# A change to a kernel

A Trainium2 kernel in raw Bass. Each change is traced through the code before it is run; then its result is given, and at the end why.

## The inputs

From the reference program:

~~~python
D_MODEL = 1024
BATCH = 1
SEQ = 2048
DEPTH = 1
GRID_W = 64
Q_BLOCK = 128
ROPE_THETA = 10000.0
EPS = 1e-6
D_MIX = D_MODEL
A_HEAD_DIM = 64
A_WIDTH = D_MIX // 2
A_HEADS = A_WIDTH // A_HEAD_DIM
A_KV_HEADS = 2
B_WIDTH = D_MIX - A_WIDTH
B_V_HEAD_DIM = 128
B_HEADS = B_WIDTH // B_V_HEAD_DIM
B_NOPE_DIM = 64
B_ROPE_DIM = 32
B_QK_DIM = B_NOPE_DIM + B_ROPE_DIM
B_Q_RANK = 384
B_KV_RANK = 256
_SIZES = (
    A_WIDTH,
    A_KV_HEADS * A_HEAD_DIM,
    A_KV_HEADS * A_HEAD_DIM,
    A_WIDTH,
    B_Q_RANK,
    B_KV_RANK,
    B_ROPE_DIM,
    B_WIDTH,
)
N_IN = int(sum(_SIZES))
_SPLITS = tuple(int(v) for v in np.cumsum(_SIZES)[:-1])
kernel_name = "hybrid_gqa_mla_parallel_groups"
_drawn_inputs = setup_inputs
def setup_inputs(seed: int = 0) -> dict:
    key = jax.random.key(seed)
    ks = jax.random.split(key, 16)
    f32 = jnp.float32
    def w(k, shape, fan_in):
        return jax.random.normal(k, shape, f32) * (fan_in ** -0.5)
    def gain(k, shape):
        return 1.0 + 0.02 * jax.random.normal(k, shape, f32)
    return {
        "x": jax.random.normal(ks[0], (BATCH, SEQ, D_MODEL), f32),
        "norm_in": gain(ks[1], (DEPTH, D_MODEL)),
        "w_in": w(ks[2], (DEPTH, D_MODEL, N_IN), D_MODEL),
        "a_q_norm": gain(ks[3], (DEPTH, A_HEAD_DIM)),
        "a_k_norm": gain(ks[4], (DEPTH, A_HEAD_DIM)),
        "b_cq_norm": gain(ks[5], (DEPTH, B_Q_RANK)),
        "b_ckv_norm": gain(ks[6], (DEPTH, B_KV_RANK)),
        "w_uq": w(ks[7], (DEPTH, B_Q_RANK, B_HEADS * B_QK_DIM), B_Q_RANK),
        "w_ukv": w(ks[8], (DEPTH, B_KV_RANK, B_HEADS * (B_NOPE_DIM + B_V_HEAD_DIM)), B_KV_RANK),
        "b_q_norm": gain(ks[9], (DEPTH, B_QK_DIM)),
        "b_k_norm": gain(ks[10], (DEPTH, B_QK_DIM)),
        "w_out": w(ks[11], (DEPTH, D_MIX, D_MODEL), D_MIX),
    }
def setup_inputs(seed=0):
    import zlib
    import numpy as np
    out = dict(_drawn_inputs(seed))
    spreads = {}
    factors = {'norm_in': 8.0,
     'a_q_norm': 8.0,
     'a_k_norm': 8.0,
     'b_cq_norm': 8.0,
     'b_ckv_norm': 8.0,
     'b_q_norm': 8.0,
     'b_k_norm': 8.0}
    for name, (base, spread) in spreads.items():
        noise = np.random.default_rng([zlib.crc32(name.encode()), seed]).standard_normal(out[name].shape)
        drawn = base * np.exp(spread * noise) if base else spread * noise
        out[name] = __import__('jax').numpy.asarray(drawn.astype(out[name].dtype))
    for name, factor in factors.items():
        out[name] = (out[name] * factor).astype(out[name].dtype)
    return out
~~~

## The kernel

This version passes the check below. Parts that the changes do not touch are left out, as marked.

~~~python
from contextlib import ExitStack
import numpy as np
import concourse.bass as bass
from concourse import mybir
F32 = mybir.dt.float32
F16 = mybir.dt.float16
ALU = mybir.AluOpType
ACT = mybir.ActivationFunctionType
AX = mybir.AxisListType.X
P = 128
SEQ, D = 2048, 1024
EPS = 1e-6
GRID_W, THETA = 64, 10000.0
HA, GA, DA = 8, 2, 64
HB, NOPE, ROPE, DVB = 4, 64, 32, 128
DB = NOPE + ROPE
RQ, RKV = 384, 256
NIN = 2464
KT = D // P
TILES = SEQ // P
PAIRS = TILES // 2
QB = 512
# ... lines 23 to 28 left out
PROJ = {"cq": (1280, 384), "ckv": (1664, 288), "aq": (0, 512), "akv": (512, 256), "ag": (768, 512), "bg": (1952, 512)}
PORDER = ["cq", "ckv", "aq", "akv", "ag", "bg"]
def rope_tables():
    rows = SEQ // GRID_W
    row = np.repeat(np.arange(rows, dtype=np.float32), GRID_W)
    col = np.tile(np.arange(GRID_W, dtype=np.float32), rows)
    out = []
    for dim in (DA, ROPE):
        half = dim // 2
        inv = (1.0 / (np.float32(THETA) ** (np.arange(0, half, 2, dtype=np.float32) / np.float32(half)))).astype(np.float32)
        ar, ac = row[:, None] * inv[None, :], col[:, None] * inv[None, :]
        out.append(np.concatenate([np.cos(ar), np.cos(ar), np.cos(ac), np.cos(ac)], 1))
        out.append(np.concatenate([-np.sin(ar), np.sin(ar), -np.sin(ac), np.sin(ac)], 1))
    return np.concatenate(out, 1).astype(np.float32)
class Early:
    def __init__(self, region):
        part = lambda n, w: region[:, n:n + w]
        self.raw = region.bitcast(F32).rearrange("p (s c) -> p s c", s=2)
        self.ka_hl = [part(g * SEQ, SEQ) for g in range(GA)]
# ... lines 48 to 54 stand in the diff
        sem = lambda n: ctx.enter_context(nc.semaphore("p1_" + n))
        w_hi = sb("w_hi", [P, KT, NIN], F16)
        w_lo = sb("w_lo", [P, KT, NIN], F16)
        w_raw = early.raw
# ... lines 59 to 62 left out
        gin = sb("gin", [P, KT])
        gcq = sb("gcq", [P, 3])
        gckv = sb("gckv", [P, 2])
# ... lines 66 to 77 stand in the diff
        cq32 = sb("cq32", [P, RQ])
        ckv32 = sb("ckv32", [P, RKV + ROPE])
        lat_hi = sb("lat_hi", [P, RQ + RKV], F16)
# ... lines 81 to 89 left out
        va32 = sb("va32", [P, GA * DA])
        vb32 = sb("vb32", [P, HB, DVB])
        va = sb("va", [P, GA, 2 * DA + 1], F16)
# ... lines 93 to 103 stand in the diff
        s_wlo = sem("w_lo_split")
# ... lines 105 to 114 stand in the diff
        s_dlat = sem("dve_latents")
        s_ltp = sem("latT_in_psum")
        s_lt = sem("latT_in_sbuf")
# ... lines 118 to 138 left out
        ORDER = {"cq": 0, "ckv": 1, "aq": 2, "akv": 3, "ag": 4, "uq": 5, "ukv0": 6, "ukv1": 7, "bg": 8}
        T14, T15 = TILES - 2, TILES - 1
        LATE = {T14: ["cq", "ckv", "aq", "akv", "ag", "uq", "ukv0", "ukv1"],
                T15: ["cq", "ckv", "aq", "akv", None, "uq", "ukv0", "ukv1", "ag", "bg"]}
        def turn(t, name):
            if isinstance(t, int) and t >= T14:
                if (t, name) == (T14, "bg"):
                    return T15 * 9 + 3
                return t * 9 + LATE[t].index(name) - (1 if t == T15 else 0)
            return t * 9 + ORDER[name]
        def bank(t, name):
            return turn(t, name) % 3 if isinstance(t, int) else ORDER[name] % 3
# ... lines 151 to 154 left out
        xt = x.rearrange("b (t p) d -> (b t) p d", p=P)
        trt = trig.rearrange("(t p) c -> t p c", p=P)
        w3 = w_in.rearrange("l (k p) n -> (l p) k n", p=P)
        WORDER = ["cq", "ckv", "uq", "ukv", "aq", "akv", "ag", "bg"]
        pieces, slots, turns = [], [], []
        for name in WORDER:
            if name in PROJ:
                c0, w = PROJ[name]
                slot = sum(1 for r in slots if r < 2) % 2
                raw = w_raw[:, slot, 0:KT * w]
                pieces.append((raw.rearrange("p (k n) -> p k n", k=KT), w3[:, :, c0:c0 + w], gin,
                               w_hi[:, :, c0:c0 + w], w_lo[:, :, c0:c0 + w]))
            elif name == "uq":
                slot, raw = 2, zT[:, 0:9, :].rearrange("p a b -> p (a b)").bitcast(F32)
                pieces.append((raw.rearrange("p (k n) -> p k n", k=3),
                               w_uq.rearrange("l (k p) n -> (l p) k n", p=P), gcq, uq_hi, uq_lo))
            else:
                slot, raw = 3, zT[:, 9:21, :].rearrange("p a b -> p (a b)").bitcast(F32)
                pieces.append((raw.rearrange("p (k n) -> p k n", k=2),
                               w_ukv.rearrange("l (k p) n -> (l p) k n", p=P), gckv, ukv_hi, ukv_lo))
# ... lines 175 to 181 left out
        def loop(eng, body):
            body(0, True, False)
            with eng.Fori(1, PAIRS - 1) as i:
                body(i, False, False)
            body(PAIRS - 1, False, True)
        def keep_k(eng, pr, sem_k):
            for g in range(GA):
                rows = slice(64 * g, 64 * g + 64)
                for c, dsts in ((4, (early.ka_hl[g][0:64, :], early.ka_up[g][64:128, :])), (NCH + 4, (early.ka_hl[g][64:128, :],))):
                    for dst in dsts:
                        eng.dma_start(dst.rearrange("r (pr t) -> r pr t", pr=PAIRS)[:, pr, :], zT[rows, c, :]).then_inc(sem_k, 16)
# ... lines 193 to 199 stand in the diff
            sp.dma_start(gckv[:, :], g_ckv.rearrange("l (k p) -> (l p) k", p=P), allow_slow_non_contiguous=True).then_inc(s_const, 16)
            for n in range(len(pieces)):
                raw, src, gain, hi, lo = pieces[n]
                if turns[n] > 0:
                    before = max(m for m in range(n) if slots[m] == slots[n])
                    sp.wait_ge(s_whi, rows_before[before + 1])
# ... lines 206 to 213 stand in the diff
            def tile(i, h, first, last):
                t = i * 2 + h
                if not (last and h == 1):
# ... lines 217 to 225 stand in the diff
                    sp.wait_ge(s_zth, t * 16)
                    sp.wait_ge(s_ztl, t * 16)
                    store_z(i - 1)
# ... lines 229 to 232 left out
                sp.dma_start(VA[t], va[:, :, :]).then_inc(s_vst, 16)
                sp.dma_start(VB[t], vb[:, :, :]).then_inc(s_vst, 16)
# ... lines 235 to 251 left out
            def store_g(t):
                sp.wait_ge(s_ring, turn(t, "bg") + 1)
                sp.dma_start(G[t], g32[:, :]).then_inc(s_gst, 16)
            def first_q():
                for g in range(GA):
                    for s, dsts in ((0, (early.qa_hh[g][0:64, :], early.qa_hh[g][64:128, :])), (1, (early.qa_ml[g][64:128, :],))):
                        src = QA[s].rearrange("(g h) (q two) r t -> g (h q) r two t", g=GA, two=2)[g, 0]
                        for dst in dsts:
                            sp.dma_start(dst.rearrange("r (two t) -> r two t", two=2), src).then_inc(s_q0, 16)
            def store_z(pr):
                if not (isinstance(pr, int) and pr == PAIRS - 1):
                    keep_k(sp, pr, s_kst)
                for s in range(2):
                    for h2 in range(2):
                        rows = slice(64 * h2, 64 * h2 + 64)
                        sp.dma_start(QA[s].rearrange("(c h) pr r t -> h pr r c t", h=2)[h2, pr],
                                     zT[rows, NCH * s:NCH * s + 4, :]).then_inc(s_zst, 16)
                    sp.dma_start(QBd[s].rearrange("h pr r t -> pr r h t")[pr],
                                 zT[0:DB, NCH * s + 5:NCH * s + 9, :]).then_inc(s_zst, 16)
                    sp.dma_start(KBd[s].rearrange("h pr r t -> pr r h t")[pr],
                                 zT[0:DB, NCH * s + 9:NCH * s + 13, :]).then_inc(s_zst, 16)
            for t in range(TILES):
# ... lines 274 to 277 left out
            sp.wait_ge(s_zth, TILES * 16)
            sp.wait_ge(s_ztl, TILES * 16)
            store_z(PAIRS - 1)
            store_g(T15)
            sp.wait_ge(s_q0, 96)
            sp.wait_ge(s_zst, PAIRS * ZST)
            sp.wait_ge(s_kst, (PAIRS - 1) * KST)
# ... lines 285 to 292 stand in the diff
                pool.memset(z[:, CBQ:].rearrange("p (h d) -> p h d", d=P)[:, :, DB:], 0.0).then_inc(s_ones, 1)
            pool.wait_ge(s_whi, rows_before[-1])
            pool.wait_ge(s_wlo, rows_before[-1])
# ... lines 296 to 314 stand in the diff
                    last = act.activation(dst, src(ring[bank(t, name)][:, cols]), ACT.Copy)
                last.then_inc(s_ring, 1)
            def z_hi(t, h):
                act.wait_ge(s_rc, t * RC + RC)
                if not zero(t):
                    act.wait_ge(s_zth, t * 16)
                act.activation(zh[:, 0:CBQ], R[:, h, 0:CBQ], ACT.Copy)
                act.activation(latent_heads(zh), head_rows(R[:, h, :]), ACT.Copy).then_inc(s_zh, 1)
            whole = lambda r: r
            def gate(t, name):
                if name == "ag" and not zero(t):
                    act.wait_ge(s_gst, t * 16)
                evac(t, name, slice(0, 512), (g32[:, 0:512] if name == "ag" else g32[:, 512:], whole))
            def split_hi(n):
                raw, src, gain, hi, lo = pieces[n]
                for b in range(2):
                    act.wait_ge(s_w[slots[n]][b], turns[n] * 16 + 16)
                    for k in range(depth[n])[half(n, b)]:
                        act.activation(hi[:, k, :], raw[:, k, :], ACT.Copy, scale=gain[:, k:k + 1]).then_inc(s_whi, 1)
            def tile(i, h, first, last):
# ... lines 335 to 342 stand in the diff
                evac(t, "cq", slice(0, RQ), (cq32[:, :], whole))
                evac(t, "ckv", slice(0, RKV + ROPE), (ckv32[:, :], whole))
                act.wait_ge(s_ring, turn(t, "ckv") + 1)
                act.activation(junk[:, 0:RQ], cq32[:, :], ACT.Square, accum_out=ls[:, 0:1]).then_inc(s_lat, 1)
                act.activation(junk[:, RQ:RQ + RKV], ckv32[:, 0:RKV], ACT.Square, accum_out=ls[:, 1:2]).then_inc(s_lat, 1)
                act.wait_ge(s_lat, t * 5 + 2)
                act.activation(ls[:, 2:3], ls[:, 0:1], ACT.Sqrt, bias=eps[:, :], scale=1.0 / RQ).then_inc(s_lat, 1)
                act.activation(ls[:, 3:4], ls[:, 1:2], ACT.Sqrt, bias=eps[:, :], scale=1.0 / RKV).then_inc(s_lat, 1)
                if new:
                    split_hi(5)
# ... lines 353 to 355 left out
                act.activation(lat_hi[:, 0:RQ], cq32[:, :], ACT.Copy, scale=ls[:, 4:5])
                act.activation(lat_hi[:, RQ:], ckv32[:, 0:RKV], ACT.Copy, scale=ls[:, 5:6]).then_inc(s_lat, 1)
                if not (first and h == 0):
                    z_hi(t - 1, 1 - h)
                if not (last and h == 1):
                    x_hi(t + 1, 1 - h)
                evac(t, "aq", slice(0, 512), (Rh[:, 0:512], whole))
                if new:
                    split_hi(6)
# ... lines 365 to 367 left out
                if last and h == 1:
                    gate(T14, "bg")
# ... lines 370 to 372 left out
                act.activation(kb[:, :, NOPE:DB], ckv32[:, RKV:RKV + ROPE].unsqueeze(1).to_broadcast([P, HB, ROPE]), ACT.Copy)
# ... lines 374 to 378 left out
                if new:
                    split_hi(7)
                act.wait_ge(s_ring, turn(t, "ukv1") + 1)
                if not (first and h == 0):
                    act.wait_ge(s_hsum, t * 2)
                act.activation(sq[:, :], Rh, ACT.Square).then_inc(s_sq, 1)
# ... lines 385 to 388 left out
                act.activation(va[:, :, DA:2 * DA], va32[:, :].rearrange("p (g d) -> p g d", d=DA), ACT.Copy)
                act.activation(vb[:, :, DVB:2 * DVB], vb32[:, :, :], ACT.Copy).then_inc(s_vhi, 1)
                act.wait_ge(s_hsum, t * 2 + 2)
                act.activation(rstat[:, 1, 0:10], rstat[:, 0, 0:10], ACT.Sqrt, bias=eps[:, :], scale=1.0 / DA)
                act.activation(rstat[:, 1, 10:18], rstat[:, 0, 10:18], ACT.Sqrt, bias=eps[:, :], scale=1.0 / DB).then_inc(s_hdev, 1)
                if not last:
                    gate(t, "bg")
            act.wait_ge(s_const, 64)
            act.activation(ident[:, :], eye32, ACT.Copy).then_inc(s_ident, 1)
# ... lines 398 to 405 stand in the diff
            z_hi(TILES - 1, 1)
            act.wait_ge(s_zth, TILES * 16)
            act.wait_ge(s_ztl, TILES * 16)
            keep_k(act, PAIRS - 1, s_klast)
            gate(T15, "bg")
# ... lines 411 to 429 stand in the diff
                    dve.wait_ge(s_ztl, t * 16)
                dve.tensor_tensor(zl[:, 0:CBQ], R[:, h, 0:CBQ], zh[:, 0:CBQ], ALU.subtract)
                dve.tensor_tensor(latent_heads(zl), head_rows(R[:, h, :]), latent_heads(zh), ALU.subtract).then_inc(s_zl, 1)
            def split_lo(n):
                raw, src, gain, hi, lo = pieces[n]
                for k in range(depth[n]):
                    dve.wait_ge(s_whi, rows_before[n] + k + 1)
                    dve.scalar_tensor_tensor(out=lo[:, k, :], in0=raw[:, k, :], scalar=gain[:, k:k + 1],
                                             in1=hi[:, k, :], op0=ALU.mult, op1=ALU.subtract).then_inc(s_wlo, 1)
# ... lines 439 to 446 stand in the diff
                if first and h == 0:
                    split_lo(5)
                dve.wait_ge(s_dlat, t * 2 + 1)
                dve.wait_ge(s_lat, t * 5 + 5)
                dve.scalar_tensor_tensor(out=lat_lo[:, 0:RQ], in0=cq32[:, :], scalar=ls[:, 4:5], in1=lat_hi[:, 0:RQ],
                                         op0=ALU.mult, op1=ALU.subtract)
                dve.scalar_tensor_tensor(out=lat_lo[:, RQ:], in0=ckv32[:, 0:RKV], scalar=ls[:, 5:6], in1=lat_hi[:, RQ:],
                                         op0=ALU.mult, op1=ALU.subtract).then_inc(s_dlat, 1)
                if not (first and h == 0):
                    z_lo(t - 1, 1 - h)
                if not (last and h == 1):
                    x_lo(t + 1, 1 - h)
                dve.wait_ge(s_ltp, t * 2 + 1)
                dve.tensor_copy(latT[:, 0:6, :], trp[0][:, 0:6, :])
                dve.wait_ge(s_ltp, t * 2 + 2)
                dve.tensor_copy(latT[:, 6:10, :], trp[1][:, 0:4, :]).then_inc(s_lt, 1)
# ... lines 463 to 470 stand in the diff
                dve.tensor_reduce(rstat[:, 0, 0:10], sq[:, 0:CBQ].rearrange("p (h d) -> p h d", d=DA), AX, ALU.add).then_inc(s_hsum, 1)
                dve.tensor_reduce(rstat[:, 0, 10:18], sq[:, CBQ:].rearrange("p (h d) -> p h d", d=DB), AX, ALU.add).then_inc(s_hsum, 1)
                dve.wait_ge(s_vhi, t + 1)
                dve.tensor_tensor(va[:, :, 0:DA], va32[:, :].rearrange("p (g d) -> p g d", d=DA), va[:, :, DA:2 * DA], ALU.subtract)
                dve.tensor_tensor(vb[:, :, 0:DVB], vb32[:, :, :], vb[:, :, DVB:2 * DVB], ALU.subtract).then_inc(s_vlo, 1)
                dve.wait_ge(s_hdev, t + 1)
                for a, b, n in ((0, 10, DA), (10, 18, DB)):
                    dve.tensor_scalar(rstat[:, 3, a:b], rstat[:, 0, a:b], 1.0 / n, EPS, ALU.mult, ALU.add)
                dve.reciprocal(rstat[:, 2, :], rstat[:, 1, :]).then_inc(s_rc, 1)
                dve.wait_ge(s_rc, t * RC + 1)
                dve.tensor_tensor(rstat[:, 4, :], rstat[:, 2, :], rstat[:, 3, :], ALU.mult).then_inc(s_rc, 1)
                dve.wait_ge(s_rc, t * RC + 2)
                dve.scalar_tensor_tensor(out=rstat[:, 5, :], in0=rstat[:, 4, :], scalar=-0.5, in1=rstat[:, 2, :],
                                         op0=ALU.mult, op1=ALU.mult).then_inc(s_rc, 1)
                dve.wait_ge(s_rc, t * RC + 3)
                dve.scalar_tensor_tensor(out=rstat[:, 2, :], in0=rstat[:, 5, :], scalar=1.5, in1=rstat[:, 2, :],
                                         op0=ALU.add, op1=ALU.mult).then_inc(s_rc, 1)
# ... lines 488 to 490 left out
                dve.tensor_tensor(ra, ra, rstat[:, 2, 0:10].unsqueeze(2).to_broadcast([P, 10, DA]), ALU.mult)
                dve.tensor_tensor(rb, rb, rstat[:, 2, 10:18].unsqueeze(2).to_broadcast([P, 8, DB]), ALU.mult).then_inc(s_rc, 1)
# ... lines 493 to 495 left out
                dve.tensor_tensor(Rh, Rh, gains[:, :], ALU.mult).then_inc(s_rc, 1)
# ... lines 497 to 501 left out
                for r, t2, nh, c0, w in parts:
# ... lines 503 to 506 left out
                    for f in range(2):
                        last_op = dve.tensor_tensor(tv[:, :, :, f, :], rv[:, :, :, 1 - f, :],
                                                    sv[:, :, f, :].unsqueeze(1).to_broadcast([P, nh, 2, c]), ALU.mult)
                last_op.then_inc(s_rc, 1)
                dve.wait_ge(s_rc, t * RC + 7)
                for r, t2, nh, c0, w in parts:
                    last_op = dve.tensor_tensor(r, r, tr[:, c0:c0 + w].unsqueeze(1).to_broadcast([P, nh, w]), ALU.mult)
                last_op.then_inc(s_rc, 1)
                dve.wait_ge(s_rc, t * RC + 8)
                for r, t2, nh, c0, w in parts:
                    last_op = dve.tensor_tensor(r, r, t2, ALU.add)
# ... lines 518 to 527 stand in the diff
        @block.tensor
        def _(pe):
            def weights(piece, k):
                pe.wait_ge(s_whi, rows_before[WORDER.index(piece)] + k + 1)
                pe.wait_ge(s_wlo, rows_before[WORDER.index(piece)] + k + 1)
            def project(t, name, w, piece, steps, new):
                ring_t = ring[bank(t, name)]
                if not (new and ORDER[name] < 3):
                    pe.wait_ge(s_ring, turn(t, name) - 2)
                for k, terms in enumerate(steps):
                    if new:
                        weights(piece, k)
                    for m, (a, b) in enumerate(terms):
                        last = pe.matmul(ring_t[:, 0:w], a, b, start=(k == 0 and m == 0),
                                         stop=(k == len(steps) - 1 and m == len(terms) - 1))
                last.then_inc(s_proj, 1)
            def proj_in(t, h, name, new):
                c0, w = PROJ[name]
                cols = slice(c0, c0 + w)
# ... lines 547 to 563 stand in the diff
                if not new:
                    pe.wait_ge(s_lt, t)
                for b, (c0, nk) in enumerate(((0, 3), (RQ, 2))):
                    for s, src in enumerate((lat_hi, lat_lo)):
                        for k in range(nk):
                            last = pe.transpose(trp[b][:, s * nk + k, :], src[:, c0 + k * P:c0 + (k + 1) * P], ident[:, :])
                    last.then_inc(s_ltp, 1)
# ... lines 571 to 577 stand in the diff
                proj_in(t, h, "akv", new)
                transpose_latents(t, new)
                if last and h == 1:
                    proj_in(T14, 0, "bg", False)
# ... lines 582 to 586 left out
                project(t, "uq", 384, "uq", steps, new)
                for n in range(2):
                    cols = slice(384 * n, 384 * n + 384)
# ... lines 590 to 608 stand in the diff
    N = SEQ // QB * HB
    N32, NP = 4, 12
# ... lines 611 to 617 left out
    with ExitStack() as ctx:
        sb = lambda n, s, d=F32: ctx.enter_context(nc.sbuf_tensor("p2_" + n, s, d))
        ps = lambda n, s, d=F32: ctx.enter_context(nc.psum_tensor("p2_" + n, s, d))
        sem = lambda n: ctx.enter_context(nc.semaphore("p2_" + n))
        ka_hl, ka_up = early.ka_hl, early.ka_up
        qa_hh, qa_ml = early.qa_hh, early.qa_ml
        vas = sb("vas", [P, TILES, GA, 2 * DA + 1], F16)
# ... lines 625 to 629 left out
        vbs = sb("vbs", [P, TILES, 2 * DVB + 1], F16)
# ... lines 631 to 643 left out
        mx = ps("mx", [P, 2, QB])
        st = ps("st", [P, 2, 2, QB])
        acc = ps("acc", [P, 2, 512])
# ... lines 647 to 652 left out
        s_const = sem("constants")
# ... lines 654 to 669 left out
        UNITS = [(0, "a"), (1, "a"), (0, "b")]
        def y_before(i, pos):
            return i * 5 + 2 * pos
        def lo_done(eng, i, s, b):
            eng.wait_ge(s_lo if b == 0 else s_lop, i * HALF + s + 1)
        def hi_done(eng, i, s):
# ... lines 676 to 678 left out
            if s in DVE_HI:
                eng.wait_ge(s_hid, i * len(DVE_HI) + dve_before + 1)
            else:
                eng.wait_ge(s_hi, i * (HALF - len(DVE_HI)) + s - dve_before + 1)
        def rows_done(eng, i, pos):
            eng.wait_ge(s_mr[pos], (i + 1) * (32 if UNITS[pos][1] == "a" else 64))
# ... lines 685 to 690 left out
        def loop(eng, body):
            body(0, True, False)
            with eng.Fori(1, N - 1) as i:
# ... lines 694 to 697 left out
        def _(sp):
            def load_q(i, pos):
                g, kind = UNITS[pos]
                if kind == "a":
                    for s, dsts in ((0, (qa_hh[g][0:64, :], qa_hh[g][64:128, :])), (1, (qa_ml[g][64:128, :],))):
                        src = QA[s].rearrange("(g h) (q two) r t -> g (h q) r two t", g=GA, two=2)[g, i]
                        for dst in dsts:
                            sp.dma_start(dst.rearrange("r (two t) -> r two t", two=2), src).then_inc(s_q[pos], 16)
                else:
                    for dst, s, r0, r1 in ((qb_1[0:96, :], 0, 0, 96), (qb_1[96:128, :], 0, 0, 32),
                                           (qb_2[0:64, :], 0, 32, 96), (qb_2[64:128, :], 1, 0, 64),
                                           (qb_3[0:32, :], 1, 64, 96), (qb_3[64:96, :], 1, 64, 96)):
                        src = QBd[s].rearrange("h (q two) r t -> (h q) r two t", two=2)[i]
                        sp.dma_start(dst.rearrange("r (two t) -> r two t", two=2), src[r0:r1]).then_inc(s_q[pos], 16)
            def load_kb(h):
                for dst, s, r0, r1 in ((kb_1[0:96, :], 0, 0, 96), (kb_1[96:128, :], 1, 0, 32),
                                       (kb_2[0:64, :], 1, 32, 96), (kb_2[64:128, :], 0, 0, 64),
                                       (kb_3[0:32, :], 0, 64, 96), (kb_3[64:96, :], 0, 64, 96)):
                    src = KBd[s, h].rearrange("pr r t -> r pr t")[r0:r1]
                    sp.dma_start(dst.rearrange("r (pr t) -> r pr t", pr=PAIRS), src).then_inc(s_kb, 16)
            def load_bm(i, h):
                sp.dma_start(kb_m[:, :].rearrange("r (pr t) -> r pr t", pr=PAIRS),
                             KBd[0, h].rearrange("pr r t -> r pr t")).then_inc(s_bm, 16)
                sp.dma_start(qb_m[:, :].rearrange("r (two t) -> r two t", two=2),
                             QBd[0].rearrange("h (q two) r t -> (h q) r two t", two=2)[i]).then_inc(s_bm, 16)
            def load_vb(h):
                sp.dma_start(vbs[:, :, :], VB.rearrange("t p h c -> h p t c")[h]).then_inc(s_vb, 16)
# ... lines 725 to 743 left out
            sp.dma_start(vas[:, :, :, :], VA.rearrange("t p g c -> p t g c")).then_inc(s_va, 16)
            load_vb(0)
            max_rows(0, 0)
            sp.dma_start(w_raw[:, :, :], w_out.rearrange("l (k p) n -> (l p) k n", p=P)).then_inc(s_wout, 16)
# ... lines 748 to 774 left out
        def _(pool):
            def unit(i, pos, first):
# ... lines 777 to 780 left out
                if kind == "a":
                    pool.tensor_tensor(ysum[:, :, 0:w], acc_sb[:, :, 0:DA], acc_sb[:, :, DA:2 * DA], ALU.add).then_inc(s_y, 1)
                    src = ysum[:, :, 0:w]
                    pool.wait_ge(s_y, y_before(i, pos) + 1)
                else:
                    src = acc_sb[:, :, 0:w]
# ... lines 787 to 789 left out
                pool.tensor_tensor(yout[:, pos % 2, :, 0:w], src, rden[:, :].unsqueeze(2).to_broadcast([P, QT, w]),
                                   ALU.mult).then_inc(s_y, 1)
            def lo(i, s, first):
# ... lines 793 to 796 left out
                pool.tensor_tensor(pl[:, s % NP, 1, :], p32[:, s % N32, QB:], ph[:, s % NP, 1, :], ALU.subtract).then_inc(s_lop, 1)
# ... lines 798 to 805 left out
        def _(act):
            def copy_acc(i, pos, first):
# ... lines 808 to 810 left out
                act.activation(acc_sb[:, :, :].rearrange("p (b j) c -> p b j c", b=2), accv, ACT.Copy).then_inc(s_acc, 1)
            def step(i, s, first):
                n = i * HALF + s
                scale = float(1.0 / np.sqrt(DA if UNITS[s // STEPS][1] == "a" else DB))
# ... lines 815 to 818 left out
                act.activation(p32[:, s % N32, :], st[:, s % 2, :, :].rearrange("p a b -> p (a b)"), ACT.Exp,
                               scale=scale).then_inc(s_exp, 1)
# ... lines 821 to 827 left out
                act.activation(ph[:, s % NP, :, :].rearrange("p a b -> p (a b)"), p32[:, s % N32, :], ACT.Copy).then_inc(s_hi, 1)
# ... lines 829 to 834 left out
        def _(dve):
# ... lines 836 to 839 left out
            def max_done(i, upos, start):
# ... lines 841 to 846 left out
                dve.tensor_scalar(mpair[:, pos, 0, :], rowmax[:, :], -1.0 / ONE, None, ALU.mult).then_inc(s_md, 1)
                dve.wait_ge(s_md, u * 3 + 2)
                dve.scalar_tensor_tensor(out=mpair[:, pos, 1, :], in0=rowmax[:, :], scalar=-1.0 / ONE,
                                         in1=mpair[:, pos, 0, :], op0=ALU.mult, op1=ALU.subtract).then_inc(s_md, 1)
# ... lines 851 to 856 left out
            def lo(i, s, first):
# ... lines 858 to 861 left out
                dve.tensor_tensor(pl[:, s % NP, 0, :], p32[:, s % N32, 0:QB], ph[:, s % NP, 0, :], ALU.subtract).then_inc(s_lo, 1)
# ... lines 863 to 879 left out
            dve.memset(kb_3[32:34, :], ONE).then_inc(s_const, 1)
            dve.memset(kb_3[96:98, :], ONE).then_inc(s_const, 1)
# ... lines 882 to 889 left out
        def _(pe):
# ... lines 891 to 907 left out
            def loaded(i, pos):
                if UNITS[pos][1] == "a":
                    if not zero(i):
# ... lines 911 to 913 left out
            def scores(i, s, first):
# ... lines 915 to 924 left out
                for b in range(2):
                    k0 = (s % STEPS * 2 + b) * P
                    keys = slice(k0, k0 + P)
                    out = st[:, s % 2, b, :]
# ... lines 929 to 934 left out
                if kind == "b":
                    for b, r0 in ((0, 0), (1, 64)):
                        k0 = (s % STEPS * 2 + b) * P
                        end = pe.matmul(st[:, s % 2, b, :], kb_3[r0:r0 + 34, k0:k0 + P], qb_3[r0:r0 + 34, :],
                                        start=False, stop=True)
                end.then_inc(s_st, 1)
            def pv(i, v, first):
# ... lines 942 to 953 left out
                for j in range(QT):
                    hi, lo = ph[:, slot, b, j * P:(j + 1) * P], pl[:, slot, b, j * P:(j + 1) * P]
                    a = accv[:, j // 2, j % 2, :]
                    new, end = t == 0 and j % 2 == 0, t == TILES - 1
# ... lines 958 to 976 left out
            pe.wait_ge(s_const, 2)
# ... lines 978 to 983 left out
def phase3(nc, x, w_raw, YA, YB, G, out):
    WS = 64.0
    with ExitStack() as ctx:
        sb = lambda n, s, d=F32: ctx.enter_context(nc.sbuf_tensor("p3_" + n, s, d))
        ps = lambda n, s, d=F32: ctx.enter_context(nc.psum_tensor("p3_" + n, s, d))
        sem = lambda n: ctx.enter_context(nc.semaphore("p3_" + n))
        w_hi = sb("w_hi", [P, KT, D], F16)
        w_lo = sb("w_lo", [P, KT, D], F16)
        ya = sb("ya", [P, 2, HA, DA])
        yb = sb("yb", [P, 2, HB, DVB])
        gt = sb("gt", [P, 2, D])
        sg = sb("sg", [P, 2, D])
        xr = sb("xr", [P, 2, D])
        yg = sb("yg", [P, 2, D])
        yh = sb("yh", [P, 2, D], F16)
        yl = sb("yl", [P, 2, D], F16)
        yT = sb("yT", [P, 2, 2, KT, P], F16)
        res = sb("res", [P, 2, D])
        po = [[ps(f"po{b}{c}", [P, 512]) for c in range(2)] for b in range(2)]
# ... lines 1003 to 1006 left out
        s_x = [sem("x_loaded0"), sem("x_loaded1")]
# ... lines 1008 to 1016 left out
        xt = x.rearrange("b (t p) d -> (b t) p d", p=P)
        ot = out.rearrange("b (t p) d -> (b t) p d", p=P)
        def loop(eng, body):
            for h in range(2):
                body(h, h, 0, True, False)
            with eng.Fori(1, PAIRS - 1) as i:
                for h in range(2):
                    body(i * 2 + h, h, i, False, False)
            for h in range(2):
                body(TILES - 2 + h, h, PAIRS - 1, False, True)
        def load_yg(eng, t, h):
            for g in range(GA):
                eng.dma_start(ya[:, h, g * 4:g * 4 + 4, :], YA[g].rearrange("h t p d -> t p h d")[t]).then_inc(s_y[h], 16)
            eng.dma_start(yb[:, h], YB.rearrange("h t p d -> t p h d")[t]).then_inc(s_y[h], 16)
            eng.dma_start(gt[:, h, :], G[t]).then_inc(s_g[h], 16)
        block = ctx.enter_context(nc.Block())
        @block.sync
        def _(sp):
            for t in range(2):
                load_yg(sp, t, t)
            for t in range(2):
                sp.dma_start(xr[:, t, :], xt[t]).then_inc(s_x[t], 16)
            def turn(t, h, free):
                sp.wait_ge(s_yh, t + 1)
                if free:
                    sp.wait_ge(s_po, t * 2 - 2)
                sp.dma_start_transpose(yT[:, h, 0], yh[:, h, :]).then_inc(s_yt[h], 16)
                sp.wait_ge(s_yl, t + 1)
                sp.dma_start_transpose(yT[:, h, 1], yl[:, h, :]).then_inc(s_ytl[h], 16)
            turn(0, 0, False)
            def tile(t, h, i, first, last):
                if not (last and h == 1):
                    turn(t + 1, 1 - h, not (first and h == 0))
                sp.wait_ge(s_res, t * 2 + 2)
                sp.dma_start(ot[t], res[:, h, :]).then_inc(s_out[h], 16)
                if not last:
                    sp.dma_start(xr[:, h, :], xt[t + 2]).then_inc(s_x[h], 16)
            for t in range(TILES):
                tile(t, t % 2, t // 2, t < 2, t >= TILES - 2)
# ... lines 1056 to 1058 left out
        def _(act):
            def silu(t, h, i, early):
                act.wait_ge(s_g[h], i * 16 + 16)
                if not early:
                    act.wait_ge(s_yg, t * 2 - 2)
                act.activation(sg[:, h, :], gt[:, h, :], ACT.Silu).then_inc(s_sg, 1)
            def split_hi(c):
                for k in range(KT // 2):
                    ks, cols = slice(2 * k, 2 * k + 2), slice(c * 512, (c + 1) * 512)
                    act.activation(w_hi[:, ks, cols], w_raw[:, ks, cols], ACT.Copy, scale=WS).then_inc(s_whi, 1)
            split_hi(0)
            silu(0, 0, 0, True)
            def tile(t, h, i, first, last):
# ... lines 1072 to 1074 left out
                act.activation(yh[:, h, :], yg[:, h, :], ACT.Copy).then_inc(s_yh, 1)
                if not last:
                    load_yg(act, t + 2, h)
                if first and h == 0:
                    split_hi(1)
# ... lines 1080 to 1083 left out
        def _(dve):
            def gate(t, h, i, early):
                dve.wait_ge(s_y[h], i * 48 + 48)
                dve.wait_ge(s_sg, t + 1)
                if not early:
                    dve.wait_ge(s_yh, t - 1)
                    dve.wait_ge(s_yl, t - 1)
                dve.tensor_tensor(yg[:, h, 0:512], ya[:, h].rearrange("p h d -> p (h d)"), sg[:, h, 0:512], ALU.mult).then_inc(s_yg, 1)
                dve.tensor_tensor(yg[:, h, 512:], yb[:, h].rearrange("p h d -> p (h d)"), sg[:, h, 512:], ALU.mult).then_inc(s_yg, 1)
            def residual(t, h, i, early):
                for c in range(2):
                    cols = slice(c * 512, (c + 1) * 512)
                    dve.wait_ge(s_po, t * 2 + c + 1)
                    dve.wait_ge(s_x[h], i * 16 + 16)
                    if not early:
                        dve.wait_ge(s_out[h], i * 16)
                    dve.scalar_tensor_tensor(out=res[:, h, cols], in0=po[h][c][:, :], scalar=1.0 / WS, in1=xr[:, h, cols],
                                             op0=ALU.mult, op1=ALU.add).then_inc(s_res, 1)
            def split_lo(c):
                for k in range(KT // 2):
                    ks, cols = slice(2 * k, 2 * k + 2), slice(c * 512, (c + 1) * 512)
                    dve.wait_ge(s_whi, c * (KT // 2) + k + 1)
                    dve.scalar_tensor_tensor(out=w_lo[:, ks, cols], in0=w_raw[:, ks, cols], scalar=WS,
                                             in1=w_hi[:, ks, cols], op0=ALU.mult, op1=ALU.subtract).then_inc(s_wlo, 1)
            split_lo(0)
            gate(0, 0, 0, True)
            def tile(t, h, i, first, last):
# ... lines 1111 to 1113 left out
                dve.tensor_tensor(yl[:, h, :], yg[:, h, :], yh[:, h, :], ALU.subtract).then_inc(s_yl, 1)
                if first and h == 0:
                    split_lo(1)
                if not (last and h == 1):
                    gate(t + 1, 1 - h, i if h == 0 else i + 1, first and h == 0)
                if not (first and h == 0):
                    residual(t - 1, 1 - h, i - 1 if h == 0 else i, first or (isinstance(i, int) and i == 0))
            loop(dve, tile)
            residual(TILES - 1, 1, PAIRS - 1, False)
        @block.tensor
        def _(pe):
            def tile(t, h, i, first, last):
                pe.wait_ge(s_yt[h], i * 16 + 16)
                pe.wait_ge(s_ytl[h], i * 16 + 16)
                for c in range(2):
# ... lines 1129 to 1131 left out
                    for k in range(KT):
                        if first and h == 0 and k % 2 == 0:
                            pe.wait_ge(s_wlo, c * (KT // 2) + k // 2 + 1)
                        for m, (s, w) in enumerate(((0, w_hi), (0, w_lo), (1, w_hi))):
                            mm = pe.matmul(po[h][c][:, :], yT[:, h, s, k, :], w[:, k, cols],
# ... lines 1137 to 1143 stand in the diff
    KBd = dram("kb", [2, HB, PAIRS, DB, 2 * P])
# ... lines 1145 to 1155 stand in the diff
def kernel(**inputs):
    import concourse.bacc as _bacc
    from concourse.bass_utils import run_bass_kernel_spmd as _run
# ... lines 1159 to 1165 stand in the diff
    nc = _bacc.Bacc("TRN2", target_bir_lowering=False, num_devices=1)
    arrays, args = {}, []
    for name, v in named.items():
        arrays[f"in_{name}"] = v
        args.append(nc.dram_tensor(f"in_{name}", v.shape, mybir.dt.from_np(v.dtype), kind="ExternalInput").ap())
    args.append(nc.dram_tensor("out_0", (1, SEQ, D), F32, kind="ExternalOutput").ap())
    layer(nc, *args)
    r = _run(nc, [arrays], core_ids=[0])
    return r.results[0]["out_0"]
~~~

## The check

Each version is built for the chip and then run in the instruction-level simulator with its race detector on. The run must end, and the outputs must be finite and agree with the reference within bounds. A version can fail by a data race, a semaphore race, a deadlock, NaN or inf, wrong values, a read of memory that it has not written, or a refusal by the build. The simulator fills memory that was never written with NaN and refuses most reads of bytes that still belong to an earlier tile.

## Change 1, to the kernel above

~~~diff
--- before.py
+++ after.py
@@ -48,7 +48,7 @@
         self.ka_up = [part((GA + g) * SEQ, SEQ) for g in range(GA)]
         self.qa_hh = [part(2 * GA * SEQ + g * QB, QB) for g in range(GA)]
         self.qa_ml = [part(2 * GA * SEQ + (GA + g) * QB, QB) for g in range(GA)]
-def phase1(nc, early, x, w_in, w_uq, w_ukv, g_in, g_cq, g_ckv, g_heads, trig, eye, QA, QBd, KBd, VA, VB, G):
+def phase1(nc, early, x, x_cols, w_in, w_uq, w_ukv, g_in, g_cq, g_ckv, g_heads, trig, eye, RS, QA, QBd, KBd, VA, VB, G):
     with ExitStack() as ctx:
         sb = lambda n, s, d=F32: ctx.enter_context(nc.sbuf_tensor("p1_" + n, s, d))
         ps = lambda n, s, d=F32: ctx.enter_context(nc.psum_tensor("p1_" + n, s, d))
@@ -66,12 +66,12 @@
         gains = sb("gains", [P, NZ])
         ident = sb("ident", [P, P], F16)
         eps = sb("eps", [P, 1])
-        xin = sb("xin", [P, 2, D])
+        xin = sb("xin", [P, D])
+        xcol = sb("xcol", [P, KT, P])
+        rsb = sb("rsb", [P, 2, P])
         trg = sb("trg", [P, 2, 192])
         stat = sb("stat", [P, 2, 8])
         lstat = sb("lstat", [P, 2, 8])
-        xh = sb("xh", [P, D], F16)
-        xl = sb("xl", [P, D], F16)
         junk = sb("junk", [P, D])
         eye32 = junk[:, 0:P]
         xT = sb("xT", [P, 2, 2, KT, P], F16)
@@ -93,11 +93,13 @@
         vb = sb("vb", [P, HB, 2 * DVB + 1], F16)
         g32 = sb("g32", [P, D])
         ring = [ps(f"ring{i}", [P, 512]) for i in range(3)]
-        xtp = [ps(f"xtp{i}", [P, KT, P], F16) for i in range(2)]
         trp = [ps(f"trp{i}", [P, KT, P], F16) for i in range(2)]
         s_const = sem("const_loaded")
         s_gains = sem("gains_loaded")
-        s_x = [sem("x_loaded0"), sem("x_loaded1")]
+        s_x = sem("x_loaded")
+        s_xc = sem("x_columns_loaded")
+        s_rs = sem("rstd_stored")
+        s_rsb = [sem("rstd_rows_loaded0"), sem("rstd_rows_loaded1")]
         s_trig = [sem("trig_loaded0"), sem("trig_loaded1")]
         s_w = [[sem(f"w{r}_half{b}_loaded") for b in range(2)] for r in range(4)]
         s_whi = sem("w_hi_split")
@@ -105,10 +107,11 @@
         s_ident = sem("ident_ready")
         s_eps = sem("eps_ready")
         s_ones = sem("ones_ready")
-        s_ax = sem("act_x_chain")
-        s_dx = sem("dve_x")
-        s_xtp = sem("xT_in_psum")
-        s_xt = sem("xT_in_sbuf")
+        s_ax = sem("act_x_statistics")
+        s_dx = sem("rstd_ready")
+        s_xs = sem("x_scaled")
+        s_xh = sem("x_hi")
+        s_xt = sem("x_lo")
         s_proj = sem("proj_done")
         s_ring = sem("ring_read")
         s_lat = sem("act_latents")
@@ -193,7 +196,10 @@
         block = ctx.enter_context(nc.Block())
         @block.sync
         def _(sp):
-            sp.dma_start(xin[:, 0, :], xt[0]).then_inc(s_x[0], 16)
+            def load_x(t):
+                sp.wait_ge(s_ax, t * 2)
+                sp.dma_start(xin[:, :], xt[t]).then_inc(s_x, 16)
+            sp.dma_start(xin[:, :], xt[0]).then_inc(s_x, 16)
             sp.dma_start(gin[:, :], g_in.rearrange("l (k p) -> (l p) k", p=P), allow_slow_non_contiguous=True).then_inc(s_const, 16)
             sp.dma_start(eye32, eye).then_inc(s_const, 16)
             sp.dma_start(gcq[:, :], g_cq.rearrange("l (k p) -> (l p) k", p=P), allow_slow_non_contiguous=True).then_inc(s_const, 16)
@@ -206,8 +212,12 @@
                     sp.wait_ge(s_wlo, rows_before[before + 1])
                 for b in range(2):
                     sp.dma_start(raw[:, half(n, b), :], src[:, half(n, b), :]).then_inc(s_w[slots[n]][b], 16)
+                if n == 0:
+                    sp.dma_start(xcol[:, :, :], x_cols[0]).then_inc(s_xc, 16)
                 if n == 1:
-                    sp.dma_start(xin[:, 1, :], xt[1]).then_inc(s_x[1], 16)
+                    load_x(1)
+                if n == 3:
+                    load_x(2)
                 if n == 6:
                     sp.dma_start(trg[:, 0, :], trt[0]).then_inc(s_trig[0], 16)
                     sp.dma_start(gains[:, :], g_heads.partition_broadcast(P)).then_inc(s_gains, 16)
@@ -217,9 +227,11 @@
                     if not (first and h == 0):
                         sp.wait_ge(s_rc, t * RC)
                     sp.dma_start(trg[:, 1 - h, :], trt[t + 1]).then_inc(s_trig[1 - h], 16)
-                if not last:
-                    sp.wait_ge(s_dx, t * 2 + 2)
-                    sp.dma_start(xin[:, h, :], xt[t + 2]).then_inc(s_x[h], 16)
+                if t + 3 < TILES:
+                    load_x(t + 3)
+                if t + 2 < TILES:
+                    sp.wait_ge(s_xt, t + 2)
+                    sp.dma_start(xcol[:, :, :], x_cols[t + 2]).then_inc(s_xc, 16)
                 if t > 0:
                     turn_z(t - 1)
                 if h == 0 and not first:
@@ -285,8 +297,17 @@
             sp.wait_ge(s_klast, KST)
             sp.wait_ge(s_vst, TILES * 32)
             sp.wait_ge(s_gst, TILES * 16)
+        def spread_rstd(eng, t):
+            eng.wait_ge(s_dx, t + 1)
+            eng.dma_start(RS[t], stat[:, t % 2, 2:3]).then_inc(s_rs, 16)
+            eng.wait_ge(s_rs, t * 16 + 16)
+            if t > 1:
+                eng.wait_ge(s_xs, t - 1)
+            eng.dma_start(rsb[:, t % 2, :], RS[t].partition_broadcast(P)).then_inc(s_rsb[t % 2], 16)
         @block.gpsimd
         def _(pool):
+            spread_rstd(pool, 0)
+            spread_rstd(pool, 1)
             pool.memset(va[:, :, 2 * DA:2 * DA + 1], 1.0).then_inc(s_ones, 1)
             pool.memset(vb[:, :, 2 * DVB:2 * DVB + 1], 1.0).then_inc(s_ones, 1)
             for z in (zh, zl):
@@ -296,19 +317,23 @@
             for g in range(GA):
                 pool.memset(early.ka_up[g][0:64, :], ONE)
                 pool.memset(early.qa_ml[g][0:64, :], 0.0)
+            for t in range(2, TILES):
+                spread_rstd(pool, t)
         @block.scalar
         def _(act):
             def x_stat(t, h):
                 st = stat[:, h, :]
-                act.wait_ge(s_x[h], x_count(t, h))
-                act.activation(junk[:, 0:D], xin[:, h, :], ACT.Square, accum_out=st[:, 0:1]).then_inc(s_ax, 1)
-                act.wait_ge(s_ax, t * 3 + 1)
+                act.wait_ge(s_x, t * 16 + 16)
+                act.activation(junk[:, 0:D], xin[:, :], ACT.Square, accum_out=st[:, 0:1]).then_inc(s_ax, 1)
+                act.wait_ge(s_ax, t * 2 + 1)
+                if not early_x(t):
+                    act.wait_ge(s_rs, t * 16 - 16)
                 act.activation(st[:, 1:2], st[:, 0:1], ACT.Sqrt, bias=eps[:, :], scale=1.0 / D).then_inc(s_ax, 1)
             def x_hi(t, h):
-                act.wait_ge(s_dx, t * 2 + 1)
-                if not zero(t):
-                    act.wait_ge(s_xtp, t * 2)
-                act.activation(xh[:, :], xin[:, h, :], ACT.Copy, scale=stat[:, h, 2:3]).then_inc(s_ax, 1)
+                act.wait_ge(s_xs, t + 1)
+                if not early_x(t):
+                    act.wait_ge(s_proj, turn(t - 2, "bg") + 1)
+                act.activation(xT[:, h, 0], xcol[:, :, :], ACT.Copy).then_inc(s_xh, 1)
             def evac(t, name, cols, *pairs):
                 act.wait_ge(s_proj, turn(t, name) + 1)
                 for dst, src in pairs:
@@ -335,8 +360,8 @@
                 t = i * 2 + h
                 Rh = R[:, h, :]
                 new = first and h == 0
-                if not (last and h == 1):
-                    x_stat(t + 1, 1 - h)
+                if not last:
+                    x_stat(t + 2, h)
                 ls = lstat[:, h, :]
                 if not (first and h == 0):
                     act.wait_ge(s_dlat, t * 2)
@@ -398,8 +423,10 @@
             act.wait_ge(s_ident, 1)
             act.wait_ge(s_eps, 1)
             x_stat(0, 0)
+            split_hi(0)
+            x_stat(1, 1)
             x_hi(0, 0)
-            for n in range(5):
+            for n in range(1, 5):
                 split_hi(n)
             loop(act, lambda i, first, last: [tile(i, h, first, last) for h in range(2)])
             gate(T15, "ag")
@@ -411,19 +438,16 @@
         @block.vector
         def _(dve):
             def x_rstd(t, h):
-                dve.wait_ge(s_ax, t * 3 + 2)
+                dve.wait_ge(s_ax, t * 2 + 2)
                 dve.reciprocal(stat[:, h, 2:3], stat[:, h, 1:2]).then_inc(s_dx, 1)
+            def x_scale(t, h):
+                dve.wait_ge(s_xc, t * 16 + 16)
+                dve.wait_ge(s_rsb[h], (t - h) * 8 + 16)
+                dve.tensor_tensor(xcol[:, :, :], xcol[:, :, :], rsb[:, h, :].unsqueeze(1).to_broadcast([P, KT, P]),
+                                  ALU.mult).then_inc(s_xs, 1)
             def x_lo(t, h):
-                dve.wait_ge(s_dx, t * 2 + 1)
-                dve.wait_ge(s_ax, t * 3 + 3)
-                if not zero(t):
-                    dve.wait_ge(s_xtp, t * 2)
-                dve.scalar_tensor_tensor(out=xl[:, :], in0=xin[:, h, :], scalar=stat[:, h, 2:3], in1=xh[:, :],
-                                         op0=ALU.mult, op1=ALU.subtract).then_inc(s_dx, 1)
-            def xt_evac(t, h):
-                for s in range(2):
-                    dve.wait_ge(s_xtp, t * 2 + s + 1)
-                    dve.tensor_copy(xT[:, h, s], xtp[s][:, :, :]).then_inc(s_xt, 1)
+                dve.wait_ge(s_xh, t + 1)
+                dve.tensor_tensor(xT[:, h, 1], xcol[:, :, :], xT[:, h, 0], ALU.subtract).then_inc(s_xt, 1)
             def z_lo(t, h):
                 dve.wait_ge(s_zh, t + 1)
                 if not zero(t):
@@ -439,8 +463,10 @@
             def tile(i, h, first, last):
                 t = i * 2 + h
                 Rh = R[:, h, :]
+                if not last:
+                    x_rstd(t + 2, h)
                 if not (last and h == 1):
-                    x_rstd(t + 1, 1 - h)
+                    x_scale(t + 1, 1 - h)
                 ls = lstat[:, h, :]
                 dve.wait_ge(s_lat, t * 5 + 4)
                 dve.reciprocal(ls[:, 4:6], ls[:, 2:4]).then_inc(s_dlat, 1)
@@ -463,8 +489,6 @@
                 if first and h == 0:
                     for n in range(6, 8):
                         split_lo(n)
-                if not (last and h == 1):
-                    xt_evac(t + 1, 1 - h)
                 dve.wait_ge(s_sq, t + 1)
                 if not (first and h == 0):
                     dve.wait_ge(s_hdev, t)
@@ -518,10 +542,12 @@
                 last_op.then_inc(s_rc, 1)
             dve.memset(eps[:, :], EPS).then_inc(s_eps, 1)
             x_rstd(0, 0)
+            dve.wait_ge(s_const, 64)
+            split_lo(0)
+            x_rstd(1, 1)
+            x_scale(0, 0)
             x_lo(0, 0)
-            xt_evac(0, 0)
-            dve.wait_ge(s_const, 64)
-            for n in range(5):
+            for n in range(1, 5):
                 split_lo(n)
             loop(dve, lambda i, first, last: [tile(i, h, first, last) for h in range(2)])
             z_lo(TILES - 1, 1)
@@ -547,17 +573,6 @@
                 steps = [[(xT[:, h, 0, k, :], w_hi[:, k, cols]), (xT[:, h, 0, k, :], w_lo[:, k, cols]),
                           (xT[:, h, 1, k, :], w_hi[:, k, cols])] for k in range(KT)]
                 project(t, name, w, name, steps, new)
-            def transpose_x(t, h):
-                for s, src in enumerate((xh, xl)):
-                    if s == 0:
-                        pe.wait_ge(s_ax, t * 3 + 3)
-                    else:
-                        pe.wait_ge(s_dx, t * 2 + 2)
-                    if not zero(t):
-                        pe.wait_ge(s_xt, t * 2 - 1 + s)
-                    for k in range(KT):
-                        last = pe.transpose(xtp[s][:, k, :], src[:, k * P:(k + 1) * P], ident[:, :])
-                    last.then_inc(s_xtp, 1)
             def transpose_latents(t, new):
                 pe.wait_ge(s_lat, t * 5 + 5)
                 pe.wait_ge(s_dlat, t * 2 + 2)
@@ -571,7 +586,7 @@
             def tile(i, h, first, last):
                 t = i * 2 + h
                 new = first and h == 0
-                pe.wait_ge(s_xt, t * 2 + 2)
+                pe.wait_ge(s_xt, t + 1)
                 proj_in(t, h, "cq", new)
                 proj_in(t, h, "ckv", new)
                 proj_in(t, h, "aq", new)
@@ -590,19 +605,16 @@
                     steps = [[(latT[:, 6 + k, :], ukv_hi[:, k, cols]), (latT[:, 6 + k, :], ukv_lo[:, k, cols]),
                               (latT[:, 8 + k, :], ukv_hi[:, k, cols])] for k in range(2)]
                     project(t, f"ukv{n}", 384, "ukv", steps, new)
-                if not (last and h == 1):
-                    transpose_x(t + 1, 1 - h)
                 if not last:
                     proj_in(t, h, "bg", new)
             pe.wait_ge(s_ident, 1)
-            transpose_x(0, 0)
             loop(pe, lambda i, first, last: [tile(i, h, first, last) for h in range(2)])
             proj_in(T15, 1, "ag", False)
             proj_in(T15, 1, "bg", False)
 def zero(t):
     return isinstance(t, int) and t == 0
-def x_count(t, h):
-    return (t - h) * 8 + 16
+def early_x(t):
+    return isinstance(t, int) and t < 2
 def phase2(nc, early, QA, QBd, KBd, VA, VB, YA, YB, w_out, w_raw):
     STEPS = 8
     HALF = 3 * STEPS
@@ -1137,7 +1149,7 @@
                                            start=(k == 0 and m == 0), stop=(k == KT - 1 and m == 2))
                     mm.then_inc(s_po, 1)
             loop(pe, tile)
-def layer(nc, x, w_in, w_uq, w_ukv, g_in, g_cq, g_ckv, g_heads, trig, eye, w_out, out):
+def layer(nc, x, x_cols, w_in, w_uq, w_ukv, g_in, g_cq, g_ckv, g_heads, trig, eye, w_out, out):
     dram = lambda n, s, d=F16: nc.dram_tensor("scratch_" + n, s, d, kind="Internal").ap()
     QA = dram("qa", [2, HA, PAIRS, DA, 2 * P])
     QBd = dram("qb", [2, HB, PAIRS, DB, 2 * P])
@@ -1145,11 +1157,12 @@
     VA = dram("va", [TILES, P, GA, 2 * DA + 1])
     VB = dram("vb", [TILES, P, HB, 2 * DVB + 1])
     G = dram("g", [TILES, P, D], F32)
+    RS = dram("rs", [TILES, P], F32)
     YA = dram("ya", [GA, HB, TILES, P, DA], F32)
     YB = dram("yb", [HB, TILES, P, DVB], F32)
     with nc.sbuf_tensor("early", [P, 2 * KT * 512 * 2], F16) as region:
         early = Early(region[:, :])
-        phase1(nc, early, x, w_in, w_uq, w_ukv, g_in, g_cq, g_ckv, g_heads, trig, eye, QA, QBd, KBd, VA, VB, G)
+        phase1(nc, early, x, x_cols, w_in, w_uq, w_ukv, g_in, g_cq, g_ckv, g_heads, trig, eye, RS, QA, QBd, KBd, VA, VB, G)
         with nc.sbuf_tensor("w_out_raw", [P, KT, D], F32) as w_raw:
             phase2(nc, early, QA, QBd, KBd, VA, VB, YA, YB, w_out, w_raw)
             phase3(nc, x, w_raw, YA, YB, G, out)
@@ -1159,7 +1172,7 @@
     a = {k: np.ascontiguousarray(v) for k, v in inputs.items()}
     heads = [a["a_q_norm"]] * HA + [a["a_k_norm"]] * GA + [a["b_q_norm"]] * HB + [a["b_k_norm"]] * HB
     named = {
-        "x": a["x"], "w_in": a["w_in"], "w_uq": a["w_uq"], "w_ukv": a["w_ukv"], "g_in": a["norm_in"],
+        "x": a["x"], "x_cols": np.ascontiguousarray(a["x"].reshape(TILES, P, KT, P).transpose(0, 3, 2, 1)), "w_in": a["w_in"], "w_uq": a["w_uq"], "w_ukv": a["w_ukv"], "g_in": a["norm_in"],
         "g_cq": a["b_cq_norm"], "g_ckv": a["b_ckv_norm"], "g_heads": np.concatenate(heads, axis=1).reshape(NZ),
         "trig": rope_tables(), "eye": np.eye(P, dtype=np.float32), "w_out": a["w_out"],
     }
~~~

### Trace

1. The diff in order.
   - `phase1` and `layer` gain `x_cols` (host-transposed x) and `RS` (DRAM scratch `[TILES, P]`).
   - SBUF: `xin` shrinks to one slot; `xcol [P, KT, P]` and `rsb [P, 2, P]` appear; `xh` and `xl` go. PSUM: both `xtp` tiles go.
   - Semaphores: `s_x` becomes single; `s_xc`, `s_rs`, `s_rsb[2]`, `s_xs`, `s_xh` are new; `s_xtp` goes; `s_ax` counts 2 per tile, `s_dx` 1, `s_xt` 1.
   - SP prologue: `xin` tile 0, `x_cols[0]` after piece 0, `load_x(1)` after piece 1, `load_x(2)` after piece 3.
   - SP tile: `load_x(t + 3)`, then `x_cols[t + 2]` behind `s_xt >= t + 2`.
   - Pool: `spread_rstd` for tiles 0 and 1 before the memsets, 2 to 15 after.
   - ACT: `x_stat` runs two tiles ahead; `x_hi` copies `xcol` into `xT[:, h, 0]`; prologue reordered around `split_hi(0)`.
   - DVE: `x_scale` in place on `xcol`, `x_lo` into `xT[:, h, 1]`, `xt_evac` removed, prologue reordered.
   - PE: `transpose_x` removed, tile wait is `s_xt >= t + 1`. `early_x(t)` replaces `x_count`. The host adds `x_cols`.

2. Space and shapes. Per partition SBUF loses 4096 (xin) + 2048 + 2048 and gains 4096 + 1024, so it shrinks. PSUM shrinks by two banks. `x.reshape(TILES, P, KT, P).transpose(0, 3, 2, 1)` gives [tile, column within k, k, token], which matches `xcol` and the lhsT layout of `xT[:, h, s, k, :]`. The new DVE and ACT operands lie in SBUF, and Pool only issues DMAs here. `stat[:, t % 2, 2:3]` is [P, 1] while `RS[t]` is [P]; both name 128 elements, and whether the builder wants equal ranks is something the Trainium skill does not say.

3. Is the single `xin` safe? `load_x(t)` waits `s_ax >= 2t`, which is both activations of `x_stat(t - 1)`. `x_stat(t)` waits `s_x >= 16t + 16`. At t=1: 2 and 32; at t=2: 4 and 48. One load is in flight at a time, so the full-increment rule for a DMA semaphore holds.

4. Is `stat` reused too early? `x_stat(2, 0)` writes column 0 after the wait `s_ax >= 3` of `x_stat(1)`, so the Sqrt of tile 0 has finished reading it. Column 1 is written after `s_rs >= 16`, which implies RS[0] stored and therefore the reciprocal of tile 0 done. Column 2 is written by `x_rstd(2)` after `s_ax >= 6`, behind that same wait. Ordered.

5. `RS` and `rsb`. Pool waits the full `s_rs` count before the broadcast read, which answers the DMA page's rule that two DMAs on one queue are unordered. `rsb[t % 2]` for t=2 waits `s_xs >= 1`, so `x_scale(0)` has read it. `s_rsb[0]` is awaited at 16, then 32 for t=2; `s_rsb[1]` at 16 for t=1.

6. Startup by hand.
   - ACT: ident, `x_stat(0)` brings `s_ax` to 2; `split_hi(0)`; `x_stat(1)` needs `s_x` 32.
   - SP: pieces 0 and 1, then `load_x(1)` on `s_ax >= 2`. It proceeds and `s_ax` reaches 4.
   - DVE: `x_rstd(0)`, `split_lo(0)`, `x_rstd(1)`, then `x_scale(0)` with `s_xc >= 16` (met by `x_cols[0]`) and `s_rsb[0] >= 16` (met by Pool). `s_xs` = 1.
   - ACT `x_hi(0)`: `s_xh` = 1. DVE `x_lo(0)`: `s_xt` = 1. Pieces 1 to 4 are then split on both engines.
   - `ident` overlays `junk`; `act.wait_ge(s_ident, 1)` stands before the Square that overwrites `eye32`.

   The first tile's input is produced without a stall.

7. First loop trip, DVE tile 0. `x_rstd(2, 0)` waits `s_ax >= 6`; ACT tile 0 begins with `x_stat(2, 0)`, for which `load_x(2)` ran after piece 3 and `s_rs >= 16` holds. It passes. Then `x_scale(1, 1)` runs `dve.wait_ge(s_xc, t * 16 + 16)`, which is `s_xc >= 32`. Who supplies the second 16?

8. The increments of `s_xc` are two lines. One is `sp.dma_start(xcol[:, :, :], x_cols[0])` under `if n == 0`. The other is `x_cols[t + 2]` in the SP tile, whose first value is `x_cols[2]` at t=0. No line loads `x_cols[1]`. Could an omitted line do so? `x_cols` and `s_xc` are new names, so an unchanged omitted line cannot use them; the hunk offsets also agree (206 to 212, 217 to 227, 285 to 297), leaving no hidden addition between.

9. Could the load of `x_cols[2]` meet the count anyway, with wrong data? It stands behind `sp.wait_ge(s_xt, t + 2)`, that is 2 at t=0. `s_xt` = 2 comes only from `x_lo(1)`, which waits `s_xh >= 2`, from `x_hi(1)`, which waits `s_xs >= 2`, from the very `x_scale(1)` that is blocked. A cycle closes: DVE waits for SP, SP waits for DVE.

10. SP does not even get that far. Slots by the counting line are cq 0, ckv 1, aq 0, akv 1, ag 0, bg 1. Piece 7 (bg) has a positive turn and waits `s_wlo >= rows_before[6]`, meaning piece 5 (akv) has been split by DVE. `split_lo(5)` stands in DVE tile 0 after `x_scale(1, 1)`, so SP stays in the piece loop with `s_xc` at 16. This is a second closed wait on the same missing increment.

11. The other engines follow. ACT tile 0 reaches the latent reciprocals and waits on DVE's `s_dlat`. PE needs `s_dlat >= 2` in `transpose_latents(0)`. Pool stores RS[2] and its broadcast waits only `s_xs >= 1`; tile 3 then has no `s_dx`. None of them increments `s_xc`.

12. Remaining places. `x_hi(t)` for t >= 2 waits for `bg` of t - 2, the last reader of that `xT` half in ordinary tiles; for T14 and T15 the readers are tiles 12 and 13, in ordinary order. The rewrite of `xcol` is behind `x_lo` of the previous tile. No race is seen before the stall.

13. Weighing. The missing load of `x_cols[1]` leaves `s_xc` at 16 against a wait for 32, on every schedule, in the first tile. The builder's view of the [P, 1] to [P] store is a small residual. The forecast is a deadlock.

Verdict before the run: it deadlocks (chance of passing: 2 in 100).

### Result

The version deadlocked.

~~~text
DeadlockException: Deadlock detected!
simulate(): machine quiescent with 23 timeline(s) still parked — deadlock:
  core 0 I-1167: parked on SemWait { wait: SyncWait { sync_type: semaphore, id: 103, ant_name: Some("p1_x_columns_loaded"), wait_mode: sem_ge_imm, wait_value: Some(32), wait_reg: None }, receive_overhead_ns: 11 }
  core 0 I-1768: parked on SemWait { wait: SyncWait { sync_type: semaphore, id: 118, ant_name: Some("p1_w_lo_split"), wait_mode: sem_ge_imm, wait_value: Some(30), wait_reg: None }, receive_overhead_ns: 29 }
  core 0 I-498: parked on SemWait { wait: SyncWait { sync_type: semaphore, id: 117, ant_name: Some("p1_w_hi_split"), wait_mode: sem_ge_imm, wait_value: Some(53), wait_reg: None }, receive_overhead_ns: 8 }
  core 0 I-654: parked on SemWait { wait: SyncWait { sync_type: semaphore, id: 130, ant_name: Some("p1_dve_latents"), wait_mode: sem_ge_imm, wait_value: Some(1), wait_reg: None }, receive_overhead_ns: 8 }
[cut]
~~~

## Trying a fix

Step 8 found it: `p1_x_columns_loaded` is `s_xc`, parked at 32 because nothing loads `x_cols[1]`. A repair must load it once `s_xt` reaches 1; after `load_x(2)`, `x_lo(0)` needs no later piece. The other printed waits follow; the list is cut.

~~~diff
--- before.py
+++ after.py
@@ -219,4 +219,6 @@
                 if n == 3:
                     load_x(2)
+                    sp.wait_ge(s_xt, 1)
+                    sp.dma_start(xcol[:, :, :], x_cols[1]).then_inc(s_xc, 16)
                 if n == 6:
                     sp.dma_start(trg[:, 0, :], trt[0]).then_inc(s_trig[0], 16)
~~~

The new load lifts `s_xc` to 32 for `x_scale(1, 1)`, and `x_cols[2]` then supplies 48 for tile 2. The wait on `s_xt` keeps `xcol` until `x_lo(0)` has read it; `x_lo(0)` depends only on piece 0, the constants, the first two `xin` loads and `RS[0]`, so no new cycle closes. No storage is added. The risk is a later race that the stall hid, such as in the reuse of `xT`; the printed waits order that reuse. Chance of passing: 88 in 100.

The patched version passed the check.

The run confirms that the missing `x_cols[1]` load was the fault; the patched version was not run on a chip. The patch cures it and keeps the change. The forecast's "depends only on" is false: `x_lo(0)` also needs `x_cols[0]` and `eps`. Pieces 4 to 7 now issue behind the `s_xt` wait. By the code, right after `load_x(1)` would serve too; no run tested that.

## Why change 1 failed

The rule comes from the code: an in-place buffer consumed tile by tile needs one load per tile. Before the change, `sp.dma_start(xin[:, 1, :], xt[1])` filled the second slot, so a loop that starts at `t + 2` was complete. A chip would hang too, since no instruction that can still run supplies the count, and the Trainium skill's hang page names unsatisfiable semaphore waits as a cause. That was not run.

The trace in hindsight. The forecast was right. Steps 7 and 8 decided it.

Step 11 has one false part and one that misplaces a stall. "Pool stores RS[2]" is wrong: `spread_rstd(pool, 2)` stands after `pool.wait_ge(s_whi, rows_before[-1])`, which is 53, while the last split that ACT can reach, `split_hi(5)`, ends at 37. "PE needs `s_dlat >= 2` in `transpose_latents(0)`" is true of the code, but PE stops earlier: `proj_in(t, h, "akv", new)` comes first and waits for `s_wlo` 30, with the count at 29.

Step 6 also misnames a buffer: `eye32` is the slice of `junk`, while `ident` is an SBUF tensor of its own. The wait it cites does protect `eye32`.

Step 10's second wait holds, 37 against 29, and the patched version releases it. The doubt in step 2 about storing a [P, 1] source to `RS[t]` is settled: the version built and ran.

To carry over. When a loop body loads tile t + 2, list the loads by tile index and check that other lines load tile 0 and tile 1 before the first waits that need them. Then compare the semaphore's increments with each wait value of the consumer.
